# One residual block: S5 and LRU mixers, gated FFN, gated embedding

A Trainium2 kernel in Tile, and a series of changes to it. Each change is traced through the code, then its result is given.

The kernel normalises the input, transposes it to feature-major tiles, and splits activations and weights into a high and a low fp32r part, so each product of split operands is three PE matmuls accumulated in a PSUM bank. An S5 branch builds its tables on the chip, stores them in DRAM and runs as block matrices plus Vector-engine scans. An LRU branch does a convolution, two gates per direction and a forward and a backward scan. Both branches are joined in a residual `hres`, followed by a normed gated FFN, a gated per-layer embedding and a final norm. Tagged pools hand out slots in SBUF and PSUM, and the framework derives all semaphores from tile accesses.

## The inputs

The reference program's inputs, by name, type and shape:

~~~text
x: float32 [1, 1024, 1024]
p: float32 [1, 1, 1024, 256]
g_mix: float32 [1, 1024]
w_in: float32 [1, 1024, 5120]
s5_lambda_re: float32 [1, 2, 64, 64]
s5_lambda_im: float32 [1, 2, 64, 64]
s5_log_dt: float32 [1, 2, 64]
s5_b_re: float32 [1, 2, 64, 64, 16]
s5_b_im: float32 [1, 2, 64, 64, 16]
s5_c_re: float32 [1, 2, 64, 16, 64]
s5_c_im: float32 [1, 2, 64, 16, 64]
s5_d: float32 [1, 1024]
s5_glu_w: float32 [1, 1024, 1024]
s5_glu_b: float32 [1, 1024]
w_a_out: float32 [1, 1024, 1024]
lru_conv_w: float32 [1, 4, 1024]
lru_conv_b: float32 [1, 1024]
lru_wa: float32 [1, 2, 4, 256, 256]
lru_ba: float32 [1, 2, 1024]
lru_wx: float32 [1, 2, 4, 256, 256]
lru_bx: float32 [1, 2, 1024]
lru_a_logit: float32 [1, 2, 1024]
w_b_out: float32 [1, 1024, 1024]
w_o: float32 [1, 1024, 1024]
g_ffn: float32 [1, 1024]
w_ff_gate: float32 [1, 1024, 2816]
w_ff_up: float32 [1, 1024, 2816]
w_ff_down: float32 [1, 2816, 1024]
g_ple: float32 [1, 1024]
w_ple_gate: float32 [1, 1024, 1024]
w_ple_proj: float32 [1, 256, 1024]
g_final: float32 [1024]
~~~

## The kernel

This version passes the check below.

~~~python
import math
from contextlib import ExitStack
import concourse.bass as bass
import concourse.tile as tile
from concourse import mybir
from concourse.masks import make_identity
F32 = mybir.dt.float32
F32R = mybir.dt.float32r
I32 = mybir.dt.int32
AF = mybir.ActivationFunctionType
ALU = mybir.AluOpType
PSUM = bass.MemoryType.PSUM
DRAM = bass.MemoryType.DRAM
MUL, ADD, SUB, MAX, MIN = ALU.mult, ALU.add, ALU.subtract, ALU.max, ALU.min
S = 1024
D = 1024
KT = 8
EPS = 1e-6
MAGIC = 12582912.0
GELU_C = math.sqrt(2.0 / math.pi)
HID = 2816
NHID = HID // 128
O_T1, O_T2, O_LA, O_LB = 0, 64, 128, 192
O_B1, O_B2 = 256, 384
O_C0, O_S0 = 512, 640
O_K1, O_K2 = 768, 896
O_C1, O_S1 = 1024, 1088
O_R = 1152
TABW = 1168
def block_kernel(tc, a, out, dbg=None):
    nc = tc.nc
    V, A, T, G = nc.vector, nc.scalar, nc.tensor, nc.gpsimd
    dma = nc.sync.dma_start
    ctx = ExitStack()
    def hp():
        return tc.high_priority()
    cp = ctx.enter_context(tc.tile_pool(name="const", bufs=1))
    wp = ctx.enter_context(tc.tile_pool(name="wp", bufs=2))
    op = ctx.enter_context(tc.tile_pool(name="op", bufs=3))
    pm = ctx.enter_context(tc.tile_pool(name="pm", bufs=2, space=PSUM))
    pb = ctx.enter_context(tc.tile_pool(name="pb", bufs=2, space=PSUM))
    dp = ctx.enter_context(tc.tile_pool(name="dp", bufs=1, space=DRAM))
    def psm(name):
        return pm.tile([128, 1024], F32, name=name, tag="pm")
    def psb(name):
        return pb.tile([128, 1024], F32, name=name, tag="pb")
    def ot(name):
        return op.tile([128, 1024], F32, name=name, tag="o")
    def dram(name, shape):
        return dp.tile(shape, F32, name=name)
    def tap(name, ap):
        if dbg is not None and name in dbg:
            dma(dbg[name], ap)
    ident = cp.tile([128, 128], F32, name="ident")
    make_identity(nc, ident)
    ones = cp.tile([128, 128], F32, name="ones")
    G.memset(ones, 1.0)
    epsc = cp.tile([128, 1], F32, name="epsc")
    G.memset(epsc, EPS)
    hpi = cp.tile([128, 1], F32, name="hpi")
    G.memset(hpi, math.pi / 2)
    sgn = cp.tile([128, 1], F32, name="sgn")
    G.memset(sgn[0:64, :], 1.0)
    G.memset(sgn[64:128, :], -1.0)
    xap = a["x"][0].rearrange("(c j) d -> j c d", j=8)
    oap = out[0].rearrange("(c j) d -> j c d", j=8)
    xn_cm = tc.tile_pool(name="xn", bufs=1)
    xnp = xn_cm.__enter__()
    xh = [xnp.tile([128, S], F32R, name=f"xh{k}") for k in range(KT)]
    xl = [xnp.tile([128, S], F32R, name=f"xl{k}") for k in range(KT)]
    sp_cm = tc.tile_pool(name="sp", bufs=1)
    sp = sp_cm.__enter__()
    NS = 18
    def slot(name, dt=F32, shape=None):
        return sp.tile(shape or [128, 1024], dt, name=name, tag="s", bufs=NS)
    xt = []
    for j in range(8):
        t = slot(f"x{j}")
        dma(t, xap[j])
        xt.append(t)
    vrows = cp.tile([128, 128], F32, name="vrows")
    vec = cp.tile([128, 128], F32, name="vec")
    off = {}
    nr = 0
    for name, n in (("g_mix", 8), ("lru_conv_w", 32), ("lru_conv_b", 8), ("lru_ba", 16), ("lru_bx", 16),
                    ("lru_a_logit", 16), ("s5_glu_b", 8), ("g_ffn", 8), ("g_ple", 8)):
        off[name] = nr
        src = a[name]
        pat = {2: "a (r p) -> (a r) p", 3: "a b (r p) -> (a b r) p"}[len(src.shape)]
        dma(vrows[nr:nr + n, :], src.rearrange(pat, p=128))
        nr += n
    pv = psb("pv")
    T.transpose(pv[:, :nr], vrows[:nr, :], ident[:nr, :nr])
    V.tensor_copy(vec[:, :nr], pv[:, :nr])
    def vcol(name, i):
        return vec[:, off[name] + i:off[name] + i + 1]
    def vcols(name, n):
        return vec[:, off[name]:off[name] + n]
    ss = cp.tile([128, 8], F32, name="ss")
    rs = cp.tile([128, 8], F32, name="rs")
    for j in range(8):
        junk = ot("junk")
        A.activation(junk, xt[j], AF.Square, accum_out=ss[:, j:j + 1])
    for h in range(2):
        hs = slice(h * 4, h * 4 + 4)
        A.activation(rs[:, hs], ss[:, hs], AF.Sqrt, bias=epsc, scale=1.0 / D)
        V.reciprocal(rs[:, hs], rs[:, hs])
        for j in range(h * 4, h * 4 + 4):
            V.tensor_scalar(xt[j], xt[j], rs[:, j:j + 1], None, MUL)
        for k in range(KT):
            pt = (psb if k % 2 else psm)("ptx")
            for j in range(4):
                T.transpose(pt[:, j * 128:(j + 1) * 128], xt[h * 4 + j][:, k * 128:(k + 1) * 128], ident)
            cs = slice(h * 512, h * 512 + 512)
            A.activation(xh[k][:, cs], pt[:, :512], AF.Identity, scale=vcol("g_mix", k))
            V.scalar_tensor_tensor(xl[k][:, cs], pt[:, :512], vcol("g_mix", k), xh[k][:, cs].bitcast(F32), MUL, SUB)
    def split(st, shape, name, bh=2):
        wh = wp.tile(shape, F32R, name=f"wh_{name}", tag="wh", bufs=bh)
        wl = wp.tile(shape, F32R, name=f"wl_{name}", tag="wl", bufs=bh)
        A.copy(wh, st)
        V.tensor_sub(wl, st, wh.bitcast(F32))
        return wh, wl
    def wload(src, name):
        with hp():
            kk, n = src.shape[0] // 128, src.shape[1]
            st = wp.tile([128, kk, n], F32, name=f"ws_{name}", tag="ws", bufs=3)
            dma(st, src.rearrange("(k p) n -> p k n", p=128))
            return split(st, [128, kk, n], name)
    def gemm(ps, w, xhs, xls, ns=(0, 1), ms=slice(0, 128), pn=None, k0=0, first=True, last=True):
        wh, wl = w
        kk = len(xhs)
        tot = 3 * kk
        i = 0
        for k in range(kk):
            for ww, xx in ((wh, xhs[k]), (wh, xls[k]), (wl, xhs[k])):
                for n in ns:
                    q = n if pn is None else pn
                    T.matmul(ps[:, q * 512:(q + 1) * 512], ww[:, k0 + k, ms], xx[:, n * 512:(n + 1) * 512],
                             start=(first and i == 0), stop=(last and i == tot - 1))
                i += 1
    w_in = a["w_in"][0]
    ud = [dram(f"ud{b}", [128, 1024]) for b in range(8)]
    for h in range(2):
        wt = []
        for k2 in range(4):
            st = slot(f"uw{k2}", shape=[128, 2, 512])
            dma(st, w_in[k2 * 256:(k2 + 1) * 256, h * 512:(h + 1) * 512].rearrange("(k p) n -> p k n", p=128))
            wh = slot(f"uwh{k2}", F32R, [128, 2, 512])
            A.copy(wh, st)
            wl = slot(f"uwl{k2}", F32R, [128, 2, 512])
            V.tensor_sub(wl, st, wh.bitcast(F32))
            wt.append((wh, wl))
        ub = [slot(f"ub{b}", shape=[128, 8, 8, 16]) for b in range(4)]
        for j in range(8):
            ps = psm("psu")
            js = slice(j * 128, (j + 1) * 128)
            i = 0
            for k in range(KT):
                wh, wl = wt[k // 2]
                for xx, ww in ((xh[k], wh), (xh[k], wl), (xl[k], wh)):
                    T.matmul(ps[:, :512], xx[:, js], ww[:, k % 2, :], start=(i == 0), stop=(i == 23))
                    i += 1
            for b in range(4):
                A.copy(ub[b][:, :, j, :], ps[:, b * 128:(b + 1) * 128].rearrange("c (g h) -> c g h", g=8))
        for b in range(4):
            dma(ud[h * 4 + b], ub[b].rearrange("c g j h -> c (g j h)"))
            tap(f"u{h * 4 + b}", ub[b].rearrange("c g j h -> c (g j h)"))
    def exp_acc(y, x, t1, t2, ti):
        V.tensor_scalar(y, x, 88.0, -87.0, MIN, MAX)
        V.tensor_scalar(t1, y, 1.4426950408889634, MAGIC, MUL, ADD)
        V.tensor_scalar(t1, t1, MAGIC, None, SUB)
        V.scalar_tensor_tensor(y, t1, -0.693359375, y, MUL, ADD)
        V.scalar_tensor_tensor(y, t1, 2.12194440e-4, y, MUL, ADD)
        V.tensor_scalar(ti, t1, 8388608.0, 127.0 * 8388608.0, MUL, ADD)
        V.tensor_scalar(t2, y, 1.9875691500e-4, None, MUL)
        for c in (1.3981999507e-3, 8.3334519073e-3, 4.1665795894e-2, 1.6666665459e-1, 5.0000001201e-1):
            V.scalar_tensor_tensor(t2, t2, c, y, ADD, MUL)
        V.tensor_tensor(t2, t2, y, MUL)
        V.tensor_tensor(t2, t2, y, ADD)
        V.scalar_tensor_tensor(y, t2, 1.0, ti.bitcast(F32), ADD, MUL)
    tab = dram("tab", [16, 128, TABW])
    def prep(n, shape, name, dt=F32):
        t = slot(name, dt, [128, 1024])
        v = t[:, :n]
        if len(shape) == 2:
            v = v.rearrange("p (a b) -> p a b", a=shape[0])
        return v
    lam = prep(512, (8, 64), "lam")
    lr, li, dt, e1, den = lam[:, 0], lam[:, 1], lam[:, 2, 0:1], lam[:, 3], lam[:, 4]
    dma(lr, a["s5_lambda_re"].rearrange("a d g p -> (a d g) p"))
    dma(li, a["s5_lambda_im"].rearrange("a d g p -> (a d g) p"))
    dma(lam[:, 2, 1:2], a["s5_log_dt"].rearrange("a d (g o) -> (a d g) o", o=1))
    ti_ = prep(64, (64,), "ti_", I32)
    exp_acc(dt, lam[:, 2, 1:2], lam[:, 2, 2:3], lam[:, 2, 3:4], ti_[:, 0:1])
    ea = lam[:, 5]
    V.tensor_scalar(ea, lr, dt, None, MUL)
    A.activation(e1, ea, AF.Tanh, scale=0.5)
    V.tensor_scalar(den, e1, -1.0, 1.0, MUL, ADD)
    V.reciprocal(den, den)
    V.scalar_tensor_tensor(e1, e1, 2.0, den, MUL, MUL)
    mg = prep(512, (8, 64), "mg")
    exp_acc(mg[:, 0], ea, lam[:, 6], lam[:, 7], ti_)
    for t in range(1, 8):
        V.tensor_tensor(mg[:, t], mg[:, t - 1], mg[:, t - 1], MUL)
    ph = prep(704, (11, 64), "ph")
    V.tensor_scalar(ph[:, 1], li, dt, None, MUL)
    V.tensor_scalar(ph[:, 0], ph[:, 1], 0.5, None, MUL)
    for t in range(2, 11):
        V.tensor_scalar(ph[:, t], ph[:, 1], float(2 ** (t - 1)), None, MUL)
    nn = prep(704, (11, 64), "nn")
    C1 = 6.28125
    C2 = 1015.0 / 524288.0
    C3 = 2.0 * math.pi - C1 - C2
    V.tensor_scalar(nn, ph, 1.0 / (2.0 * math.pi), MAGIC, MUL, ADD)
    V.tensor_scalar(nn, nn, MAGIC, None, SUB)
    for c in (C1, C2, C3):
        V.scalar_tensor_tensor(ph, nn, -c, ph, MUL, ADD)
    V.tensor_scalar(ph, ph, 3.14159, -3.14159, MIN, MAX)
    sn = prep(704, (11, 64), "sn")
    cn = prep(704, (11, 64), "cn")
    V.scalar_tensor_tensor(nn, ph, -1.0, ph, MUL, MAX)
    A.activation(sn, ph, AF.Sin)
    A.activation(cn, nn, AF.Sin, bias=hpi, scale=-1.0)
    cu, su = cn[:, 1:11], sn[:, 1:11]
    tmp = prep(1024, (16, 64), "ptmp")
    def cmul(o_r, o_i, ar, ai, br, bi, t, neg=None):
        V.tensor_tensor(o_r, ar, br, MUL)
        V.tensor_tensor(t, ai, bi, MUL)
        V.tensor_tensor(o_r, o_r, t, SUB)
        V.tensor_tensor(o_i, ar, bi, MUL)
        V.tensor_tensor(t, ai, br, MUL)
        V.tensor_tensor(o_i, o_i, t, ADD)
    pw_r = prep(512, (8, 64), "pw_r")
    pw_i = prep(512, (8, 64), "pw_i")
    for t, k in ((0, 0), (1, 1), (2, 3), (3, 7)):
        V.tensor_tensor(pw_r[:, k], mg[:, t], cu[:, t], MUL)
        V.tensor_tensor(pw_i[:, k], mg[:, t], su[:, t], MUL)
    cmul(pw_r[:, 2], pw_i[:, 2], pw_r[:, 1], pw_i[:, 1], pw_r[:, 0], pw_i[:, 0], tmp[:, 0])
    def bk(x, n):
        return x.unsqueeze(1).to_broadcast([128, n, 64])
    cmul(pw_r[:, 4:7], pw_i[:, 4:7], pw_r[:, 0:3], pw_i[:, 0:3], bk(pw_r[:, 3], 3), bk(pw_i[:, 3], 3), tmp[:, 0:3])
    fr = prep(512, (8, 64), "fr")
    fi = prep(512, (8, 64), "fi")
    n_r, n_i, d2 = nn[:, 0], nn[:, 1], nn[:, 2]
    V.tensor_tensor(n_r, e1, cu[:, 0], MUL)
    V.tensor_tensor(n_i, sn[:, 0], sn[:, 0], MUL)
    V.scalar_tensor_tensor(n_r, n_i, -2.0, n_r, MUL, ADD)
    V.tensor_tensor(n_i, mg[:, 0], su[:, 0], MUL)
    V.tensor_tensor(d2, lr, lr, MUL)
    V.tensor_tensor(den, li, li, MUL)
    V.tensor_tensor(d2, d2, den, ADD)
    V.reciprocal(d2, d2)
    V.tensor_scalar(nn[:, 3], li, -1.0, None, MUL)
    cmul(nn[:, 4], nn[:, 5], n_r, n_i, lr, nn[:, 3], tmp[:, 0])
    V.tensor_tensor(fr[:, 0], nn[:, 4], d2, MUL)
    V.tensor_tensor(fi[:, 0], nn[:, 5], d2, MUL)
    cmul(fr[:, 1:8], fi[:, 1:8], pw_r[:, 0:7], pw_i[:, 0:7], bk(fr[:, 0], 7), bk(fi[:, 0], 7), tmp[:, 0:7])
    e0r = prep(1024, (16, 64), "e0r")
    e0i = prep(1024, (16, 64), "e0i")
    e1r = prep(512, (8, 64), "e1r")
    e1i = prep(512, (8, 64), "e1i")
    for er, ei, n, t0 in ((e0r, e0i, 4, 3), (e1r, e1i, 3, 7)):
        V.memset(er[:, 0], 1.0)
        V.memset(ei[:, 0], 0.0)
        V.tensor_copy(er[:, 1], cu[:, t0])
        V.tensor_copy(ei[:, 1], su[:, t0])
        for s_ in range(1, n):
            w = 2 ** s_
            cmul(er[:, w:2 * w], ei[:, w:2 * w], er[:, 0:w], ei[:, 0:w],
                 bk(cu[:, t0 + s_], w), bk(su[:, t0 + s_], w), tmp[:, 0:w])
    def transposed(dups, name):
        for q, dtile in enumerate(dups):
            ps = psb(f"pt_{name}")
            for k in range(8):
                T.transpose(ps[:, k * 128:(k + 1) * 128], dtile[:, k, :], ident)
            yield q, ps.rearrange("p (k d) -> p k d", k=8)
    def dup(src, s0, s1, name):
        t = slot(f"dup_{name}", shape=[128, 8, 128])
        A.mul(t[:, :, 0:64], src[0], s0)
        A.mul(t[:, :, 64:128], src[1], s1)
        return t
    def table8(src0, s0, src1, s1, rev, o, name):
        t = dup((src0, src1), s0, s1, name)
        ob = slot(f"tb_{name}", shape=[128, 16, 2, 4, 8])
        for q, ps in transposed([t], name):
            for d in range(2):
                src = ps[:, :, d * 64:(d + 1) * 64].rearrange("p k (b g) -> p b g k", b=16)
                dst = ob[:, :, d]
                if rev == d:
                    dst = dst[:, :, :, ::-1]
                A.copy(dst, src)
        dma(tab[:, :, o:o + 64].rearrange("b p n -> p b n"), ob.rearrange("p b d g k -> p b (d g k)"))
    def table16(dups, o, name):
        obs = [slot(f"tb_{name}{hh}", shape=[128, 8, 2, 4, 16]) for hh in range(2)]
        for q, ps in transposed(dups, name):
            for d in range(2):
                for hh in range(2):
                    src = ps[:, :, d * 64 + hh * 32:d * 64 + hh * 32 + 32].rearrange("p k (b g) -> p b g k", b=8)
                    A.copy(obs[hh][:, :, d, :, q * 8:(q + 1) * 8], src)
        for hh in range(2):
            dma(tab[hh * 8:hh * 8 + 8, :, o:o + 128].rearrange("b p n -> p b n"),
                obs[hh].rearrange("p b d g k -> p b (d g k)"))
    table8(fr, 1.0, fr, 1.0, 0, O_T1, "t1")
    table8(fi, -1.0, fi, 1.0, 0, O_T2, "t2")
    table8(pw_r, 1.0, pw_r, 1.0, 0, O_LA, "la")
    table8(pw_i, -1.0, pw_i, 1.0, 0, O_LB, "lb")
    br, bi = slot("br", shape=[128, 64, 16]), slot("bi", shape=[128, 64, 16])
    dma(br, a["s5_b_re"].rearrange("a d g p h -> (a d g) p h"))
    dma(bi, a["s5_b_im"].rearrange("a d g p h -> (a d g) p h"))
    bsrc = [[x[:, :, q * 8:(q + 1) * 8].rearrange("d p h -> d h p") for q in range(2)] for x in (br, bi)]
    table16([dup((bsrc[0][q], bsrc[1][q]), 1.0, 1.0, "b1") for q in range(2)], O_B1, "b1")
    table16([dup((bsrc[1][q], bsrc[0][q]), 1.0, 1.0, "b2") for q in range(2)], O_B2, "b2")
    table16([dup((e0r[:, q * 8:(q + 1) * 8],) * 2, 1.0, 1.0, "c0") for q in range(2)], O_C0, "c0")
    table16([dup((e0i[:, q * 8:(q + 1) * 8],) * 2, 1.0, -1.0, "s0") for q in range(2)], O_S0, "s0")
    table8(e1r, 1.0, e1r, 1.0, None, O_C1, "c1")
    table8(e1i, 1.0, e1i, -1.0, None, O_S1, "s1")
    rd = slot("rd", shape=[128, 8, 128])
    for q, t in ((0, 3), (1, 7)):
        A.copy(rd[:, q, 0:64], mg[:, t])
        A.copy(rd[:, q, 64:128], mg[:, t])
    ps = psb("ps_r")
    for q in range(2):
        T.transpose(ps[:, q * 128:(q + 1) * 128], rd[:, q, :], ident)
    ob = slot("tb_r", shape=[128, 16, 2, 2, 4])
    for q in range(2):
        A.copy(ob[:, :, q], ps[:, q * 128:(q + 1) * 128].rearrange("p (d b g) -> p b d g", d=2, b=16))
    dma(tab[:, :, O_R:O_R + 16].rearrange("b p n -> p b n"), ob[:, :, :, :, :].rearrange("p b q d g -> p b (q d g)")
        if True else None)
    cr, ci = slot("cr", shape=[128, 16, 64]), slot("ci", shape=[128, 16, 64])
    dma(cr, a["s5_c_re"].rearrange("a d (t g) h p -> (g h) (a d t) p", g=8))
    dma(ci, a["s5_c_im"].rearrange("a d (t g) h p -> (g h) (a d t) p", g=8))
    for (s0, s1), o, nm in (((cr, ci), O_K1, "k1"), ((ci, cr), O_K2, "k2")):
        obs = [slot(f"tb_{nm}{hh}", shape=[128, 8, 2, 4, 16]) for hh in range(2)]
        dups = [dup((s0[:, q * 8:(q + 1) * 8], s1[:, q * 8:(q + 1) * 8]), 1.0, 1.0, nm) for q in range(2)]
        for d, ps in transposed(dups, nm):
            for hh in range(2):
                src = ps[:, hh * 4:hh * 4 + 4, :].rearrange("p t (b n) -> p (t b) n", b=2)
                A.activation(obs[hh][:, :, d].rearrange("p b g h -> p b (g h)"), src, AF.Identity, scale=sgn)
        for hh in range(2):
            dma(tab[hh * 8:hh * 8 + 8, :, o:o + 128].rearrange("b p n -> p b n"),
                obs[hh].rearrange("p b d g k -> p b (d g k)"))
    drow = cp.tile([64, 16], F32, name="drow")
    dcol = cp.tile([16, 64], F32, name="dcol")
    dma(drow, a["s5_d"].rearrange("a (g h) -> (a g) h", h=16))
    ps = psb("ps_d")
    T.transpose(ps[:16, :64], drow, ident[:64, :64])
    V.tensor_copy(dcol, ps[:16, :64])
    gd = [dram(f"gd{b}", [128, 1024]) for b in range(8)]
    kkd = [dram(f"kk{b}", [15, 16, 64]) for b in range(16)]
    tp = ctx.enter_context(tc.tile_pool(name="tp", bufs=2)) if False else None
    tabp_cm = tc.tile_pool(name="tabp", bufs=2)
    tabp = tabp_cm.__enter__()
    def swap(dst, src):
        A.copy(dst[0:64], src[64:128])
        A.copy(dst[64:128], src[0:64])
    def s5_mats(hb):
        tb = tabp.tile([128, TABW], F32, name="tb", tag="tb", bufs=2)
        dma(tb, tab[hb])
        def v8(o):
            return tb[:, o:o + 64].rearrange("p (d k) -> p d k", d=8)
        def v16(o):
            return tb[:, o:o + 128].rearrange("p (d k) -> p d k", d=8)
        def gen(o1, o2, q1, q2, name):
            t = slot(name, shape=[128, 8, 8, 16])
            u = slot(name + "u", shape=[128, 8, 8, 16])
            for dst, o, q in ((t, o1, q1), (u, o2, q2)):
                V.tensor_tensor(dst, v8(o).unsqueeze(3).to_broadcast([128, 8, 8, 16]),
                                v16(q).unsqueeze(2).to_broadcast([128, 8, 8, 16]), MUL)
            V.tensor_tensor(t, t, u, ADD)
            return t
        t = gen(O_T1, O_T2, O_B1, O_B2, "mt")
        k1 = v16(O_K1)
        pk = psb("pk")
        for dg in range(8):
            T.matmul(pk[:, dg * 16:(dg + 1) * 16], t[:, dg].rearrange("p j h -> p (j h)"), k1[:, dg, :],
                     start=True, stop=True)
        for g in range(4):
            zs = pk[0:16, 512 + g * 16:512 + (g + 1) * 16]
            T.matmul(zs, t[:, g, 7, :], k1[:, g, :], start=True, stop=False)
            T.matmul(zs, t[:, 4 + g, 0, :], k1[:, 4 + g, :], start=False, stop=True)
        ks = tabp.tile([128, 256], F32, name="ks", tag="ks", bufs=2)
        A.copy(ks[:, 0:128], pk[:, 0:128])
        dd = ks[0:16, 192:256]
        V.tensor_tensor(dd.rearrange("p (g h) -> p g h", g=4),
                        ident[0:16, 0:16].unsqueeze(1).to_broadcast([16, 4, 16]),
                        dcol[:, hb * 4:hb * 4 + 4].unsqueeze(2).to_broadcast([16, 4, 16]), MUL)
        V.tensor_tensor(ks[0:16, 128:192], pk[0:16, 512:576], dd, ADD)
        kd = kkd[hb]
        dma(kd[0:7].rearrange("m h n -> (m h) n"), ks[0:112, 0:64])
        dma(kd[7], ks[0:16, 128:192])
        dma(kd[8:15].rearrange("m h n -> (m h) n"), ks[16:128, 64:128])
        m0 = slot("m0", shape=[128, 8, 4, 16])if False else tabp.tile([128, 8, 64], F32, name="m0", tag="m0", bufs=2)
        for j in range(8):
            dma(m0[j * 16:(j + 1) * 16], kd[j:j + 8].rearrange("m h n -> h m n"))
        pt = psb("pmi")
        for dg in range(8):
            T.transpose(pt[:, dg * 128:(dg + 1) * 128], t[:, dg].rearrange("p j h -> p (j h)"), ident)
        mi = slot("mi", shape=[128, 8, 128])
        A.copy(mi.rearrange("p d n -> p (d n)"), pt)
        mo = gen(O_LA, O_LB, O_K1, O_K2, "mo")
        return tb, m0, mi, mo
    def s5_main(hb, mats, yt):
        tb, m0, mi, mo = mats
        b, par = hb // 2, hb % 2
        ut = tabp.tile([128, 4, 128], F32, name="ut", tag="ut", bufs=2)
        dma(ut.rearrange("p g n -> p (g n)"), ud[b][:, par * 512:(par + 1) * 512])
        pu = psb("pu")
        for g in range(4):
            T.transpose(pu[:, g * 128:(g + 1) * 128], ut[:, g, :], ident)
        U = tabp.tile([128, 4, 128], F32, name="U", tag="U", bufs=2)
        A.copy(U.rearrange("p g n -> p (g n)"), pu[:, 0:512])
        pS = psb("pS")
        for d in range(2):
            for g in range(4):
                rhs = U[:, g, :] if d == 0 else U[:, g, ::-1]
                q = d * 4 + g
                T.matmul(pS[:, q * 128:(q + 1) * 128], mi[:, q, :], rhs, start=True, stop=True)
        sh = [128, 8, 8, 16]
        def e0(o):
            return tb[:, o:o + 128].rearrange("p (d k) -> p d k", d=8).unsqueeze(2).to_broadcast(sh)
        def v4(x):
            return x.rearrange("p (d a b) -> p d a b", d=8, a=8)
        def rot_mults(src, name):
            sw = slot(name + "sw")
            swap(sw, src)
            m1, m2 = slot(name + "a"), slot(name + "b")
            V.tensor_tensor(v4(m1), v4(src), e0(O_C0), MUL)
            V.tensor_tensor(v4(m2), v4(sw), e0(O_S0), MUL)
            return m1, m2
        bb, m2 = rot_mults(pS, "ri")
        V.tensor_tensor(bb, bb, m2, ADD)
        cr_ = tabp.tile([128, 640], F32, name="carry", tag="cr", bufs=2)
        dzf = slot("dzf")
        rt = tb[:, O_R:O_R + 8]
        r16 = tb[:, O_R + 8:O_R + 16]
        dz = dzf.rearrange("p (d a b) -> p d a b", d=8, a=8)
        G.memset(dz[:, :, :, 0], 0.0)
        A.copy(dz[:, :, :, 1:16], rt.unsqueeze(2).unsqueeze(3).to_broadcast([128, 8, 8, 15]))
        dz1 = cr_[:, 128:192].rearrange("p (d k) -> p d k", d=8)
        G.memset(dz1[:, :, 0:1], 0.0)
        A.copy(dz1[:, :, 1:8], r16.unsqueeze(2).to_broadcast([128, 8, 7]))
        Y = slot("Y")
        V.tensor_tensor_scan(Y, dzf, bb, 0.0, MUL, ADD)
        def c8(i):
            return cr_[:, 192 + i * 64:256 + i * 64].rearrange("p (d k) -> p d k", d=8)
        faf, kpf = cr_[:, 192 + 128:256 + 128], cr_[:, 192 + 192:256 + 192]
        F, Fs, fa, kp, kps, ka, kb = (c8(i) for i in range(7))
        c1 = tb[:, O_C1:O_C1 + 64].rearrange("p (d k) -> p d k", d=8)
        s1 = tb[:, O_S1:O_S1 + 64].rearrange("p (d k) -> p d k", d=8)
        A.copy(Fs[0:64], v4(Y)[64:128, :, :, 15])
        A.copy(Fs[64:128], v4(Y)[0:64, :, :, 15])
        V.tensor_tensor(fa, v4(Y)[:, :, :, 15], c1, MUL)
        V.tensor_tensor(F, Fs, s1, MUL)
        V.tensor_tensor(fa, fa, F, ADD)
        V.tensor_tensor_scan(kpf, cr_[:, 128:192], faf, 0.0, MUL, ADD)
        A.copy(kps[0:64], kp[64:128])
        A.copy(kps[64:128], kp[0:64])
        V.tensor_tensor(ka[:, :, 1:8], kp[:, :, 0:7], c1[:, :, 1:8], MUL)
        V.tensor_tensor(kb[:, :, 1:8], kps[:, :, 0:7], s1[:, :, 1:8], MUL)
        V.tensor_tensor(ka[:, :, 1:8], ka[:, :, 1:8], kb[:, :, 1:8], SUB)
        V.tensor_tensor(ka[:, :, 1:8], ka[:, :, 1:8], rt.unsqueeze(2).to_broadcast([128, 8, 7]), MUL)
        V.tensor_tensor(v4(bb)[:, :, 1:8, 0], v4(bb)[:, :, 1:8, 0], ka[:, :, 1:8], ADD)
        Y2 = slot("Y2")
        V.tensor_tensor_scan(Y2, dzf, bb, 0.0, MUL, ADD)
        xa, xb_ = rot_mults(Y2, "ro")
        X = slot("X", shape=[128, 8, 128])
        G.memset(X[:, 0:4, 0:1], 0.0)
        G.memset(X[:, 4:8, 127:128], 0.0)
        xa, xb_ = (v.rearrange("p (d c) -> p d c", d=8)[:, :, 0:127] for v in (xa, xb_))
        V.tensor_tensor(X[:, 0:4, 1:128], xa[:, 0:4], xb_[:, 0:4], SUB)
        V.tensor_tensor(X[:, 4:8, 126::-1], xa[:, 4:8], xb_[:, 4:8], SUB)
        py = psb("py")
        for g in range(4):
            o = py[:, g * 128:(g + 1) * 128]
            T.matmul(o, U[:, g, :], m0[:, :, g * 16:(g + 1) * 16], start=True, stop=False)
            T.matmul(o, X[:, g, :], mo[:, g].rearrange("p j h -> p (j h)"), start=False, stop=False)
            T.matmul(o, X[:, 4 + g, :], mo[:, 4 + g].rearrange("p j h -> p (j h)"), start=False, stop=True)
        A.copy(yt[:, ::-1, par * 4:par * 4 + 4, :].rearrange("c i g h -> c g i h"),
               py[:, 0:512].rearrange("c (g i h) -> c g i h", g=4, i=8))
    def gelu2(src, dst):
        A.activation(dst, src, AF.Square)
        V.tensor_scalar(dst, dst, 0.044715, 1.0, MUL, ADD)
        V.tensor_tensor(dst, dst, src, MUL)
        A.activation(dst, dst, AF.Tanh, scale=GELU_C)
        V.scalar_tensor_tensor(dst, dst, 1.0, src, ADD, MUL)
    def s5_pair(b):
        yt = slot("yt", shape=[128, 8, 8, 16])
        for par in range(2):
            hb = b * 2 + par
            s5_main(hb, mats[hb], yt)
            if hb + 2 < 16:
                mats[hb + 2] = s5_mats(hb + 2)
        py = psb("pyT")
        for i in range(8):
            T.transpose(py[:, i * 128:(i + 1) * 128], yt[:, i].rearrange("c g h -> c (g h)"), ident)
        g2 = slot("g2")
        gelu2(py, g2)
        dma(gd[b], g2)
        tap(f"g{b}", g2)
    mats = {}
    mats[0] = s5_mats(0)
    mats[1] = s5_mats(1)
    for b in range(8):
        s5_pair(b)
    xbd = [dram(f"xbd{f}", [128, 1024]) for f in range(8)]
    ggd = [dram(f"ggd{f}", [128, 1024]) for f in range(8)]
    mad = [dram(f"mad{f}", [128, 1024]) for f in range(8)]
    mbd = [dram(f"mbd{f}", [128, 1024]) for f in range(8)]
    def inproj(kind, f):
        col = {"x": 1024, "g": 2048, "a": 3072, "b": 4096}[kind] + f * 128
        w = wload(w_in[:, col:col + 128], f"in_{kind}{f}")
        ps = psm(f"pi_{kind}{f}")
        gemm(ps, w, xh, xl)
        with hp():
            o = ot(f"oi_{kind}{f}")
            if kind == "x":
                A.copy(o.rearrange("p (c j) -> p j c", j=8), ps.rearrange("p (j c) -> p j c", j=8))
                dma(xbd[f], o)
            elif kind == "g":
                gelu2(ps, o)
                dma(ggd[f], o)
            else:
                A.activation(o, ps, AF.Tanh, scale=0.5)
                dma((mad if kind == "a" else mbd)[f], o)
    for hd in range(4):
        inproj("x", 2 * hd)
        inproj("x", 2 * hd + 1)
        inproj("g", 2 * hd)
        inproj("g", 2 * hd + 1)
    for f in range(8):
        inproj("b", f)
    for f in range(8):
        inproj("a", f)
    lt = cp.tile([128, 160], F32, name="lt")
    lti = cp.tile([128, 16], I32, name="lti")
    al = vcols("lru_a_logit", 16)
    w0, w1, w2, w3, spt, sp2, spm4 = (lt[:, i * 16:(i + 1) * 16] for i in range(7))
    hba, hbx = lt[:, 112:128], lt[:, 128:144]
    V.scalar_tensor_tensor(w0, al, -1.0, al, MUL, MIN)
    exp_acc(w1, w0, w2, w3, lti)
    V.tensor_scalar(w2, w1, 2.0, None, ADD)
    V.reciprocal(w2, w2)
    V.tensor_tensor(w1, w1, w2, MUL)
    V.tensor_tensor(w2, w1, w1, MUL)
    V.tensor_scalar(w3, w2, 1.0 / 17.0, None, MUL)
    for n in (15, 13, 11, 9, 7, 5, 3):
        V.scalar_tensor_tensor(w3, w3, 1.0 / n, w2, ADD, MUL)
    V.scalar_tensor_tensor(w3, w3, 1.0, w1, ADD, MUL)
    V.tensor_scalar(w0, al, -1.0, 0.0, MUL, MAX)
    V.scalar_tensor_tensor(spt, w3, 2.0, w0, MUL, ADD)
    V.tensor_scalar(sp2, spt, 2.0, None, MUL)
    V.tensor_scalar(spm4, spt, -4.0, None, MUL)
    V.tensor_scalar(hba, vcols("lru_ba", 16), 0.5, None, MUL)
    V.tensor_scalar(hbx, vcols("lru_bx", 16), 0.5, None, MUL)
    ybd = [dram(f"ybd{f}", [128, 1024]) for f in range(8)]
    def lru_head(hd):
        xc, xch, xcl = [], [], []
        for f in (2 * hd, 2 * hd + 1):
            xb = slot("xb")
            dma(xb, xbd[f])
            c = slot("xc")
            def cw(k):
                return vcol("lru_conv_w", k * 8 + f)
            A.activation(c, xb, AF.Identity, bias=vcol("lru_conv_b", f), scale=cw(2))
            V.scalar_tensor_tensor(c[:, 2:], xb[:, :-2], cw(0), c[:, 2:], MUL, ADD)
            V.scalar_tensor_tensor(c[:, 1:], xb[:, :-1], cw(1), c[:, 1:], MUL, ADD)
            V.scalar_tensor_tensor(c[:, :-1], xb[:, 1:], cw(3), c[:, :-1], MUL, ADD)
            ch, cl = slot("xch", F32R), slot("xcl", F32R)
            A.copy(ch, c)
            V.tensor_sub(cl, c, ch.bitcast(F32))
            xc.append(c)
            xch.append(ch)
            xcl.append(cl)
        hs = [None, None]
        for d in range(2):
            with hp():
                st = wp.tile([128, 2, 2, 256], F32, name="ws_l", tag="ws", bufs=3)
                for q, nm in enumerate(("lru_wa", "lru_wx")):
                    dma(st[:, q], a[nm][0, d, hd].rearrange("(k p) n -> p k n", p=128))
                wh, wl = split(st, [128, 2, 2, 256], "l")
            for m in range(2):
                f = 2 * hd + m
                cc = d * 8 + f
                ms = slice(m * 128, (m + 1) * 128)
                th = []
                for q, bcol in ((0, hba), (1, hbx)):
                    ps = psb("pg")
                    gemm(ps, (wh[:, q], wl[:, q]), xch, xcl, ms=ms)
                    t = slot("tg")
                    A.activation(t, ps, AF.Tanh, bias=bcol[:, cc:cc + 1], scale=0.5)
                    th.append(t)
                tr, ti = th
                s = slot("ls")
                A.activation(s, tr, AF.Tanh, bias=sp2[:, cc:cc + 1], scale=sp2[:, cc:cc + 1])
                A.activation(tr, tr, AF.Exp, bias=spm4[:, cc:cc + 1], scale=spm4[:, cc:cc + 1])
                A.activation(tr, tr, AF.Identity, bias=ones[:, 0:1])
                z = slot("lz")
                V.scalar_tensor_tensor(z, s, 1.0, tr, ADD, MUL)
                V.scalar_tensor_tensor(z, z, 4.0, tr, SUB, MUL)
                V.tensor_scalar(tr, z, -0.5, -1.0, MUL, ADD)
                A.activation(s, s, AF.Sqrt, scale=1.0 / 16.0)
                V.scalar_tensor_tensor(ti, ti, 1.0, xc[m], ADD, MUL)
                V.tensor_tensor(ti, ti, s, MUL)
                V.scalar_tensor_tensor(ti, z, -1.0, ti, MUL, MUL)
                if d == 0:
                    h = slot("lh")
                    V.tensor_tensor_scan(h, tr, ti, 0.0, MUL, ADD)
                    hs[m] = h
                else:
                    V.tensor_tensor_scan(z[:, ::-1], tr[:, ::-1], ti[:, ::-1], 0.0, MUL, ADD)
                    V.tensor_tensor(hs[m], hs[m], z, ADD)
                    gg = slot("gg")
                    dma(gg, ggd[f])
                    V.scalar_tensor_tensor(gg.rearrange("p (j c) -> p j c", j=8),
                                           hs[m].rearrange("p (c j) -> p j c", j=8), 0.5,
                                           gg.rearrange("p (j c) -> p j c", j=8), MUL, MUL)
                    dma(ybd[f], gg)
                    tap(f"yb{f}", gg)
    for hd in range(4):
        lru_head(hd)
    tabp_cm.__exit__(None, None, None)
    sp_cm.__exit__(None, None, None)
    xn_cm.__exit__(None, None, None)
    ap_ = ctx.enter_context(tc.tile_pool(name="act", bufs=1, reuse_waits="tile"))
    NA = 38
    qp = ctx.enter_context(tc.tile_pool(name="qp", bufs=1, reuse_waits="tile"))
    def act(name, dt=F32, shape=None):
        return ap_.tile(shape or [128, 1024], dt, name=name, tag="a", bufs=NA)
    def load_split(src, name, scale=1.0):
        hs_, ls_ = [], []
        for k in range(8):
            with hp():
                t = ot(f"ld_{name}{k}")
                dma(t, src[k])
            h, l = act(f"{name}h{k}", F32R), act(f"{name}l{k}", F32R)
            A.mul(h, t, scale) if scale != 1.0 else A.copy(h, t)
            V.scalar_tensor_tensor(l, t, scale, h.bitcast(F32), MUL, SUB)
            hs_.append(h)
            ls_.append(l)
        return hs_, ls_
    ybh, ybl = load_split(ybd, "yb")
    mb = []
    for m in range(8):
        w = wload(a["w_b_out"][0][:, m * 128:(m + 1) * 128], f"bo{m}")
        ps = psm("pbo")
        gemm(ps, w, ybh, ybl)
        t = act("mb")
        with hp():
            dma(t, mbd[m])
            V.scalar_tensor_tensor(t, t, 1.0, ps, ADD, MUL)
        mb.append(t)
    gh, gl = load_split(gd, "ga", 0.5)
    hgb = cp.tile([128, 8], F32, name="hgb")
    V.tensor_scalar(hgb, vcols("s5_glu_b", 8), 0.5, None, MUL)
    yah, yal = [], []
    for m in range(8):
        w = wload(a["s5_glu_w"][0][:, m * 128:(m + 1) * 128], f"gl{m}")
        ps = psm("pgl")
        gemm(ps, w, gh, gl)
        h, l = act(f"yah{m}", F32R), act(f"yal{m}", F32R)
        with hp():
            t = ot("glt")
            A.activation(t, ps, AF.Tanh, bias=hgb[:, m:m + 1], scale=0.5)
            g = ot("glg")
            V.tensor_tensor(g, gh[m].bitcast(F32), gl[m].bitcast(F32), ADD)
            V.scalar_tensor_tensor(t, t, 1.0, g, ADD, MUL)
            A.mul(h, t, 0.5)
            V.scalar_tensor_tensor(l, t, 0.5, h.bitcast(F32), MUL, SUB)
        yah.append(h)
        yal.append(l)
    mh, ml = [], []
    for m in range(8):
        w = wload(a["w_a_out"][0][:, m * 128:(m + 1) * 128], f"ao{m}")
        ps = psm("pao")
        gemm(ps, w, yah, yal)
        h, l = act(f"mh{m}", F32R), act(f"ml{m}", F32R)
        with hp():
            t = ot("ta")
            dma(t, mad[m])
            V.scalar_tensor_tensor(t, t, 1.0, ps, ADD, MUL)
            V.tensor_tensor(t, t, mb[m], ADD)
            A.mul(h, t, 0.5)
            V.scalar_tensor_tensor(l, t, 0.5, h.bitcast(F32), MUL, SUB)
        mh.append(h)
        ml.append(l)
    hres = [act(f"h{m}") for m in range(8)]
    def norm_half(n, gname, vh, vl, acc):
        cs = slice(n * 512, n * 512 + 512)
        ps = psb("pss")
        T.matmul(ps[:, 0:512], ones, acc, start=True, stop=True)
        rb = qp.tile([128, 512], F32, name="rb", tag="rb", bufs=2)
        A.activation(rb, ps[:, 0:512], AF.Sqrt, bias=epsc, scale=1.0 / D)
        V.reciprocal(rb, rb)
        for k in range(8):
            t = qp.tile([128, 512], F32, name="vt", tag="vt", bufs=2)
            V.scalar_tensor_tensor(t, hres[k][:, cs], vcol(gname, k), rb, MUL, MUL)
            A.copy(vh[k][:, cs], t)
            V.tensor_sub(vl[k][:, cs], t, vh[k][:, cs].bitcast(F32))
    def sumsq(m, n, acc):
        cs = slice(n * 512, n * 512 + 512)
        if m == 0:
            A.activation(acc, hres[m][:, cs], AF.Square)
        else:
            q = qp.tile([128, 512], F32, name="sq", tag="vt", bufs=2)
            A.activation(q, hres[m][:, cs], AF.Square)
            V.tensor_tensor(acc, acc, q, ADD)
    vh = [act(f"vh{k}", F32R) for k in range(8)] if False else None
    accs = []
    for n in range(2):
        acc = qp.tile([128, 512], F32, name="acc", tag="acc", bufs=2)
        cs = slice(n * 512, n * 512 + 512)
        for m in range(8):
            w = wload(a["w_o"][0][:, m * 128:(m + 1) * 128], f"wo{n}{m}")
            with hp():
                xr = ot("xr")
                dma(xr[:, 0:512].rearrange("c (j d) -> c j d", j=4),
                    xap[n * 4:n * 4 + 4, :, m * 128:(m + 1) * 128].rearrange("j c d -> c j d"))
            pt = psb("pxr")
            for j in range(4):
                T.transpose(pt[:, j * 128:(j + 1) * 128], xr[:, j * 128:(j + 1) * 128], ident)
            A.copy(hres[m][:, cs], pt[:, 0:512])
            ps = psm("pwo")
            gemm(ps, w, mh, ml, ns=(n,), pn=0)
            V.tensor_tensor(hres[m][:, cs], hres[m][:, cs], ps[:, 0:512], ADD)
            sumsq(m, n, acc)
        accs.append(acc)
    vh = [act(f"vh{k}", F32R) for k in range(8)]
    vl = [act(f"vl{k}", F32R) for k in range(8)]
    for n in range(2):
        norm_half(n, "g_ffn", vh, vl, accs[n])
    for m in range(8):
        tap(f"h1_{m}", hres[m])
    wg, wu, wd = a["w_ff_gate"][0], a["w_ff_up"][0], a["w_ff_down"][0]
    blocks = [4, 4, 4, 4, 4, 2]
    h0 = 0
    for nb in blocks:
        fh, fl = [], []
        for ht in range(h0, h0 + nb):
            cs = slice(ht * 128, (ht + 1) * 128)
            w = wload(wg[:, cs], f"fg{ht}")
            pg = psm("pfg")
            gemm(pg, w, vh, vl)
            w = wload(wu[:, cs], f"fu{ht}")
            pu = psb("pfu")
            gemm(pu, w, vh, vl)
            h, l = act(f"fh{ht}", F32R), act(f"fl{ht}", F32R)
            t = ot("ft")
            A.activation(t, pg, AF.Tanh, scale=0.5)
            V.scalar_tensor_tensor(t, t, 1.0, pg, ADD, MUL)
            V.tensor_tensor(t, t, pu, MUL)
            A.mul(h, t, 0.5)
            V.scalar_tensor_tensor(l, t, 0.5, h.bitcast(F32), MUL, SUB)
            fh.append(h)
            fl.append(l)
        for m2 in range(4):
            w = wload(wd[h0 * 128:(h0 + nb) * 128, m2 * 256:(m2 + 1) * 256], f"fd{h0}_{m2}")
            for mm in range(2):
                m = m2 * 2 + mm
                ps = (psm if mm else psb)("pfd")
                gemm(ps, w, fh, fl, ms=slice(mm * 128, (mm + 1) * 128))
                V.tensor_tensor(hres[m], hres[m], ps, ADD)
        h0 += nb
    for m in range(8):
        tap(f"h2_{m}", hres[m])
    pth = [act(f"pth{k}", F32R) for k in range(2)]
    ptl = [act(f"ptl{k}", F32R) for k in range(2)]
    pap = a["p"][0, 0].rearrange("(c j) d -> j c d", j=8)
    prj = []
    for h in range(2):
        pt = ot("pin")
        dma(pt.rearrange("c (j d) -> c j d", j=4), pap[h * 4:h * 4 + 4].rearrange("j c d -> c j d"))
        ps = psb("ppt")
        for k in range(2):
            for j in range(4):
                T.transpose(ps[:, k * 512 + j * 128:k * 512 + (j + 1) * 128],
                            pt[:, j * 256 + k * 128:j * 256 + (k + 1) * 128], ident)
        for k in range(2):
            cs = slice(h * 512, h * 512 + 512)
            A.copy(pth[k][:, cs], ps[:, k * 512:(k + 1) * 512])
            V.tensor_sub(ptl[k][:, cs], ps[:, k * 512:(k + 1) * 512], pth[k][:, cs].bitcast(F32))
    for m in range(8):
        if m % 4 == 0:
            w = wload(a["w_ple_proj"][0][:, m * 128:m * 128 + 512], f"pp{m}")
        ps = psb("ppj")
        gemm(ps, w, pth, ptl, ms=slice((m % 4) * 128, (m % 4 + 1) * 128))
        t = act("prj")
        A.copy(t, ps)
        prj.append(t)
    uh = [act(f"uh{k}", F32R) for k in range(8)]
    ul = [act(f"ul{k}", F32R) for k in range(8)]
    gfb = act("gfb")
    dma(gfb, a["g_final"].partition_broadcast(128))
    fs = cp.tile([128, 16], F32, name="fs")
    for n in range(2):
        acc = qp.tile([128, 512], F32, name="acc", tag="acc", bufs=2)
        for m in range(8):
            sumsq(m, n, acc)
        norm_half(n, "g_ple", uh, ul, acc)
    for n in range(2):
        cs = slice(n * 512, n * 512 + 512)
        for m in range(8):
            w = wload(a["w_ple_gate"][0][:, m * 128:(m + 1) * 128], f"pg{n}{m}")
            ps = psm("ppg")
            gemm(ps, w, uh, ul, ns=(n,), pn=0)
            t = qp.tile([128, 512], F32, name="vt2", tag="vt", bufs=2)
            A.activation(t, ps[:, 0:512], AF.Tanh, scale=0.5)
            V.scalar_tensor_tensor(t, t, 1.0, prj[m][:, cs], ADD, MUL)
            V.scalar_tensor_tensor(hres[m][:, cs], t, 0.5, hres[m][:, cs], MUL, ADD)
        for j in range(n * 4, n * 4 + 4):
            ps = psb("pfin")
            for k in range(8):
                T.transpose(ps[:, k * 128:(k + 1) * 128], hres[k][:, j * 128:(j + 1) * 128], ident)
            o = ot("fo")
            A.activation(o, ps, AF.Square, accum_out=fs[:, j:j + 1])
            A.activation(fs[:, 8 + j:9 + j], fs[:, j:j + 1], AF.Sqrt, bias=epsc, scale=1.0 / D)
            V.reciprocal(fs[:, 8 + j:9 + j], fs[:, 8 + j:9 + j])
            V.scalar_tensor_tensor(o, ps, fs[:, 8 + j:9 + j], gfb, MUL, MUL)
            dma(oap[j], o)
    ctx.close()
_INS = ["x", "p", "g_mix", "w_in", "s5_lambda_re", "s5_lambda_im", "s5_log_dt", "s5_b_re", "s5_b_im", "s5_c_re",
        "s5_c_im", "s5_d", "s5_glu_w", "s5_glu_b", "w_a_out", "lru_conv_w", "lru_conv_b", "lru_wa", "lru_ba",
        "lru_wx", "lru_bx", "lru_a_logit", "w_b_out", "w_o", "g_ffn", "w_ff_gate", "w_ff_up", "w_ff_down",
        "g_ple", "w_ple_gate", "w_ple_proj", "g_final"]
def kernel(**inputs):
    import numpy as _np
    import concourse.bacc as _bacc
    from concourse.bass_utils import run_bass_kernel_spmd as _run
    nc = _bacc.Bacc("TRN2", target_bir_lowering=False, num_devices=1)
    arrays, args = {}, {}
    for name in _INS:
        v = _np.ascontiguousarray(inputs[name])
        arrays[f"in_{name}_dram"] = v
        args[name] = nc.dram_tensor(f"in_{name}_dram", v.shape, mybir.dt.from_np(v.dtype), kind="ExternalInput").ap()
    out = nc.dram_tensor("out_0_dram", (1, S, D), F32, kind="ExternalOutput").ap()
    with tile.TileContext(nc) as tc:
        block_kernel(tc, args, out)
    r = _run(nc, [arrays], core_ids=[0])
    return r.results[0]["out_0_dram"]
~~~

## The check

Each version is built for the chip and then run in the instruction-level simulator with its race detector on. The run must end, and the outputs must be finite and agree with the reference within bounds. A version can fail by a data race (a PSUM bank conflict among them), a semaphore race, a deadlock, NaN or inf, wrong values, a read of memory that it has not written, or a refusal by the build. The simulator fills memory that was never written with NaN and refuses most reads of bytes that still belong to an earlier tile. Tile gives a tile its slot at its first write; tiles of one tag take their slots in the order in which the code first writes them, while other ready work may be reordered; a deadlock over slots is found when the kernel is built.

## Change 1, to the kernel above

~~~diff
--- before.py
+++ after.py
@@ -50,7 +50,7 @@
         return dp.tile(shape, F32, name=name)
     def tap(name, ap):
         if dbg is not None and name in dbg:
-            dma(dbg[name], ap)
+            dma(dbg[name][:, :ap.shape[1]], ap)
     ident = cp.tile([128, 128], F32, name="ident")
     make_identity(nc, ident)
     ones = cp.tile([128, 128], F32, name="ones")
@@ -98,13 +98,21 @@
         return vec[:, off[name]:off[name] + n]
     ss = cp.tile([128, 8], F32, name="ss")
     rs = cp.tile([128, 8], F32, name="rs")
+    nt = cp.tile([128, 8], F32, name="nt")
+    def rstd_newton(y, sq, t):
+        V.reciprocal(y, y)
+        V.tensor_scalar(t, sq, 1.0 / D, EPS, MUL, ADD)
+        V.tensor_tensor(t, t, y, MUL)
+        V.tensor_tensor(t, t, y, MUL)
+        V.tensor_scalar(t, t, -0.5, 1.5, MUL, ADD)
+        V.tensor_tensor(y, y, t, MUL)
     for j in range(8):
         junk = ot("junk")
         A.activation(junk, xt[j], AF.Square, accum_out=ss[:, j:j + 1])
     for h in range(2):
         hs = slice(h * 4, h * 4 + 4)
         A.activation(rs[:, hs], ss[:, hs], AF.Sqrt, bias=epsc, scale=1.0 / D)
-        V.reciprocal(rs[:, hs], rs[:, hs])
+        rstd_newton(rs[:, hs], ss[:, hs], nt[:, hs])
         for j in range(h * 4, h * 4 + 4):
             V.tensor_scalar(xt[j], xt[j], rs[:, j:j + 1], None, MUL)
         for k in range(KT):
@@ -569,6 +577,7 @@
             A.copy(ch, c)
             V.tensor_sub(cl, c, ch.bitcast(F32))
             xc.append(c)
+            tap(f"xc{f}", c)
             xch.append(ch)
             xcl.append(cl)
         hs = [None, None]
@@ -597,11 +606,17 @@
                 z = slot("lz")
                 V.scalar_tensor_tensor(z, s, 1.0, tr, ADD, MUL)
                 V.scalar_tensor_tensor(z, z, 4.0, tr, SUB, MUL)
+                if m == 0:
+                    tap(f"ts{f}_{d}", s)
                 V.tensor_scalar(tr, z, -0.5, -1.0, MUL, ADD)
-                A.activation(s, s, AF.Sqrt, scale=1.0 / 16.0)
-                V.scalar_tensor_tensor(ti, ti, 1.0, xc[m], ADD, MUL)
+                if m == 0:
+                    tap(f"ta{f}_{d}", tr)
+                A.activation(s, s, AF.Sqrt, scale=0.25)
+                V.tensor_tensor(ti, ti, xc[m], MUL)
                 V.tensor_tensor(ti, ti, s, MUL)
                 V.scalar_tensor_tensor(ti, z, -1.0, ti, MUL, MUL)
+                if m == 0:
+                    tap(f"tb{f}_{d}", ti)
                 if d == 0:
                     h = slot("lh")
                     V.tensor_tensor_scan(h, tr, ti, 0.0, MUL, ADD)
@@ -687,10 +702,17 @@
     def norm_half(n, gname, vh, vl, acc):
         cs = slice(n * 512, n * 512 + 512)
         ps = psb("pss")
-        T.matmul(ps[:, 0:512], ones, acc, start=True, stop=True)
-        rb = qp.tile([128, 512], F32, name="rb", tag="rb", bufs=2)
-        A.activation(rb, ps[:, 0:512], AF.Sqrt, bias=epsc, scale=1.0 / D)
-        V.reciprocal(rb, rb)
+        for j in range(4):
+            T.matmul(ps[:, 512 + j:513 + j], acc[:, j * 128:(j + 1) * 128], ones[:, 0:1], start=True, stop=True)
+        sq = qp.tile([128, 12], F32, name="nsq", tag="nsq", bufs=2)
+        V.tensor_copy(sq[:, 0:4], ps[:, 512:516])
+        A.activation(sq[:, 4:8], sq[:, 0:4], AF.Sqrt, bias=epsc, scale=1.0 / D)
+        rstd_newton(sq[:, 4:8], sq[:, 0:4], sq[:, 8:12])
+        dg = qp.tile([128, 512], F32, name="dg", tag="rb", bufs=2)
+        for j in range(4):
+            V.tensor_scalar(dg[:, j * 128:(j + 1) * 128], ident, sq[:, 4 + j:5 + j], None, MUL)
+        rb = ps[:, 0:512]
+        T.matmul(rb, ones, dg, start=True, stop=True)
         for k in range(8):
             t = qp.tile([128, 512], F32, name="vt", tag="vt", bufs=2)
             V.scalar_tensor_tensor(t, hres[k][:, cs], vcol(gname, k), rb, MUL, MUL)
~~~

The change narrows `tap`'s target to the tile's width, adds `rstd_newton` for the first norm and `norm_half`, rebuilds `norm_half`'s broadcast as a matmul with a diagonal `dg`, and multiplies `ti` by `xc[m]` directly with the Sqrt scale at 0.25. Two things are to be checked: whether `ps` in `norm_half` holds each token's scale on every partition when read through `rb`, and whether `ti` holds the sigmoid gate when multiplied by `xc[m]`.

`T.matmul(ps[:, 512 + j:513 + j], acc[:, j * 128:(j + 1) * 128], ones[:, 0:1], start=True, stop=True)` contracts 128 feature partitions, so columns 512 to 515 hold one sum per token, on that token's partition. `rstd_newton` leaves the reciprocal root in `sq[:, 4:8]`, and each `dg` block carries it on its diagonal. The `ones` matmul adds 128 rows of which one is nonzero, so every partition of `rb` holds the token's scale. `rb` fills columns 0 to 511, one 2 KiB bank, apart from the sums.

The gate still comes from `A.activation(t, ps, AF.Tanh, bias=bcol[:, cc:cc + 1], scale=0.5)`, so `ti` is 2σ − 1, with σ the sigmoid. `V.tensor_tensor(ti, ti, xc[m], MUL)` adds no 1. With a the decay, `s` is (1 − a)/(1 + a), its root at scale 0.25 is sqrt(s)/2, and −`z` is 2(1 + a).

The product is (2σ − 1)·`xc[m]`·sqrt(1 − a²), where the recurrence needs σ. At σ = 0.5 the input vanishes and below that its sign flips. Both scans carry this into `ybd`, so the values are wrong.

Verdict: it gives wrong values.

Result: the version gave wrong values.

~~~text
output 0 (1, 1024, 1024): relative error 9.395e-01 (under 2e-2 is asked for); farthest at (0, 109, 193): -18.239595413208008 for 13.013813972473145
~~~

## Change 2, to the kernel above

This one passes the check and is taken as given; later changes start from it.

~~~diff
--- before.py
+++ after.py
@@ -98,6 +98,14 @@
         return vec[:, off[name]:off[name] + n]
     ss = cp.tile([128, 8], F32, name="ss")
     rs = cp.tile([128, 8], F32, name="rs")
+    nt = cp.tile([128, 8], F32, name="nt")
+    def rstd_newton(y, sq, t):
+        V.reciprocal(y, y)
+        V.tensor_scalar(t, sq, 1.0 / D, EPS, MUL, ADD)
+        V.tensor_tensor(t, t, y, MUL)
+        V.tensor_tensor(t, t, y, MUL)
+        V.tensor_scalar(t, t, -0.5, 1.5, MUL, ADD)
+        V.tensor_tensor(y, y, t, MUL)
     for j in range(8):
         junk = ot("junk")
         A.activation(junk, xt[j], AF.Square, accum_out=ss[:, j:j + 1])
~~~

## Change 3, on top of change 2

~~~diff
--- before.py
+++ after.py
@@ -50,7 +50,7 @@
         return dp.tile(shape, F32, name=name)
     def tap(name, ap):
         if dbg is not None and name in dbg:
-            dma(dbg[name], ap)
+            dma(dbg[name][:, :ap.shape[1]], ap)
     ident = cp.tile([128, 128], F32, name="ident")
     make_identity(nc, ident)
     ones = cp.tile([128, 128], F32, name="ones")
@@ -112,7 +112,7 @@
     for h in range(2):
         hs = slice(h * 4, h * 4 + 4)
         A.activation(rs[:, hs], ss[:, hs], AF.Sqrt, bias=epsc, scale=1.0 / D)
-        V.reciprocal(rs[:, hs], rs[:, hs])
+        rstd_newton(rs[:, hs], ss[:, hs], nt[:, hs])
         for j in range(h * 4, h * 4 + 4):
             V.tensor_scalar(xt[j], xt[j], rs[:, j:j + 1], None, MUL)
         for k in range(KT):
@@ -539,11 +539,10 @@
         inproj("b", f)
     for f in range(8):
         inproj("a", f)
-    lt = cp.tile([128, 160], F32, name="lt")
+    lt = cp.tile([128, 112], F32, name="lt")
     lti = cp.tile([128, 16], I32, name="lti")
     al = vcols("lru_a_logit", 16)
-    w0, w1, w2, w3, spt, sp2, spm4 = (lt[:, i * 16:(i + 1) * 16] for i in range(7))
-    hba, hbx = lt[:, 112:128], lt[:, 128:144]
+    w0, w1, w2, w3, spt, sp4, spm8 = (lt[:, i * 16:(i + 1) * 16] for i in range(7))
     V.scalar_tensor_tensor(w0, al, -1.0, al, MUL, MIN)
     exp_acc(w1, w0, w2, w3, lti)
     V.tensor_scalar(w2, w1, 2.0, None, ADD)
@@ -556,10 +555,9 @@
     V.scalar_tensor_tensor(w3, w3, 1.0, w1, ADD, MUL)
     V.tensor_scalar(w0, al, -1.0, 0.0, MUL, MAX)
     V.scalar_tensor_tensor(spt, w3, 2.0, w0, MUL, ADD)
-    V.tensor_scalar(sp2, spt, 2.0, None, MUL)
-    V.tensor_scalar(spm4, spt, -4.0, None, MUL)
-    V.tensor_scalar(hba, vcols("lru_ba", 16), 0.5, None, MUL)
-    V.tensor_scalar(hbx, vcols("lru_bx", 16), 0.5, None, MUL)
+    V.tensor_scalar(sp4, spt, 4.0, None, MUL)
+    V.tensor_scalar(spm8, spt, -8.0, None, MUL)
+    tap("lt", lt)
     ybd = [dram(f"ybd{f}", [128, 1024]) for f in range(8)]
     def lru_head(hd):
         xc, xch, xcl = [], [], []
@@ -577,6 +575,7 @@
             A.copy(ch, c)
             V.tensor_sub(cl, c, ch.bitcast(F32))
             xc.append(c)
+            tap(f"xc{f}", c)
             xch.append(ch)
             xcl.append(cl)
         hs = [None, None]
@@ -591,25 +590,34 @@
                 cc = d * 8 + f
                 ms = slice(m * 128, (m + 1) * 128)
                 th = []
-                for q, bcol in ((0, hba), (1, hbx)):
+                for q, bcol in ((0, "lru_ba"), (1, "lru_bx")):
                     ps = psb("pg")
                     gemm(ps, (wh[:, q], wl[:, q]), xch, xcl, ms=ms)
                     t = slot("tg")
-                    A.activation(t, ps, AF.Tanh, bias=bcol[:, cc:cc + 1], scale=0.5)
+                    A.activation(t, ps, AF.Sigmoid, bias=vcol(bcol, cc))
                     th.append(t)
                 tr, ti = th
+                if m == 0:
+                    tap(f"tr{f}_{d}", tr)
+                    tap(f"ti{f}_{d}", ti)
                 s = slot("ls")
-                A.activation(s, tr, AF.Tanh, bias=sp2[:, cc:cc + 1], scale=sp2[:, cc:cc + 1])
-                A.activation(tr, tr, AF.Exp, bias=spm4[:, cc:cc + 1], scale=spm4[:, cc:cc + 1])
+                A.activation(s, tr, AF.Tanh, scale=sp4[:, cc:cc + 1])
+                A.activation(tr, tr, AF.Exp, scale=spm8[:, cc:cc + 1])
                 A.activation(tr, tr, AF.Identity, bias=ones[:, 0:1])
                 z = slot("lz")
                 V.scalar_tensor_tensor(z, s, 1.0, tr, ADD, MUL)
                 V.scalar_tensor_tensor(z, z, 4.0, tr, SUB, MUL)
+                if m == 0:
+                    tap(f"ts{f}_{d}", s)
                 V.tensor_scalar(tr, z, -0.5, -1.0, MUL, ADD)
-                A.activation(s, s, AF.Sqrt, scale=1.0 / 16.0)
-                V.scalar_tensor_tensor(ti, ti, 1.0, xc[m], ADD, MUL)
+                if m == 0:
+                    tap(f"ta{f}_{d}", tr)
+                A.activation(s, s, AF.Sqrt, scale=0.25)
+                V.tensor_tensor(ti, ti, xc[m], MUL)
                 V.tensor_tensor(ti, ti, s, MUL)
                 V.scalar_tensor_tensor(ti, z, -1.0, ti, MUL, MUL)
+                if m == 0:
+                    tap(f"tb{f}_{d}", ti)
                 if d == 0:
                     h = slot("lh")
                     V.tensor_tensor_scan(h, tr, ti, 0.0, MUL, ADD)
@@ -695,10 +703,17 @@
     def norm_half(n, gname, vh, vl, acc):
         cs = slice(n * 512, n * 512 + 512)
         ps = psb("pss")
-        T.matmul(ps[:, 0:512], ones, acc, start=True, stop=True)
-        rb = qp.tile([128, 512], F32, name="rb", tag="rb", bufs=2)
-        A.activation(rb, ps[:, 0:512], AF.Sqrt, bias=epsc, scale=1.0 / D)
-        V.reciprocal(rb, rb)
+        for j in range(4):
+            T.matmul(ps[:, 512 + j:513 + j], acc[:, j * 128:(j + 1) * 128], ones[:, 0:1], start=True, stop=True)
+        sq = qp.tile([128, 12], F32, name="nsq", tag="nsq", bufs=2)
+        V.tensor_copy(sq[:, 0:4], ps[:, 512:516])
+        A.activation(sq[:, 4:8], sq[:, 0:4], AF.Sqrt, bias=epsc, scale=1.0 / D)
+        rstd_newton(sq[:, 4:8], sq[:, 0:4], sq[:, 8:12])
+        dg = qp.tile([128, 512], F32, name="dg", tag="rb", bufs=2)
+        for j in range(4):
+            V.tensor_scalar(dg[:, j * 128:(j + 1) * 128], ident, sq[:, 4 + j:5 + j], None, MUL)
+        rb = ps[:, 0:512]
+        T.matmul(rb, ones, dg, start=True, stop=True)
         for k in range(8):
             t = qp.tile([128, 512], F32, name="vt", tag="vt", bufs=2)
             V.scalar_tensor_tensor(t, hres[k][:, cs], vcol(gname, k), rb, MUL, MUL)
@@ -821,7 +836,7 @@
             o = ot("fo")
             A.activation(o, ps, AF.Square, accum_out=fs[:, j:j + 1])
             A.activation(fs[:, 8 + j:9 + j], fs[:, j:j + 1], AF.Sqrt, bias=epsc, scale=1.0 / D)
-            V.reciprocal(fs[:, 8 + j:9 + j], fs[:, 8 + j:9 + j])
+            rstd_newton(fs[:, 8 + j:9 + j], fs[:, j:j + 1], nt[:, j:j + 1])
             V.scalar_tensor_tensor(o, ps, fs[:, 8 + j:9 + j], gfb, MUL, MUL)
             dma(oap[j], o)
     ctx.close()
~~~

The change switches the LRU gates to Sigmoid with rescaled constants `sp4` and `spm8`, refines all reciprocal roots with `rstd_newton`, broadcasts `norm_half`'s scale through a diagonal `dg` matmul, and adds taps. Two things are to be checked: whether the factors on `s`, `tr` and `ti` together equal those of the tanh form, and whether `rb` in PSUM holds each token's scale on every partition while `norm_half` reads it.

With σ the sigmoid, the tanh form had t = 2σ − 1, so `sp2` gave 2·`spt`·(1 + t) = 4·`spt`·σ and `spm4` gave −8·`spt`·σ. `sp4` and `spm8` times σ give the same two arguments. With a the decay, `s` is (1 − a)/(1 + a) and −`z` is 2(1 + a). `ti` was 2σ·`xc[m]`·sqrt(s)/4·2(1 + a); it is now σ·`xc[m]`·sqrt(s)/2·2(1 + a). Both equal σ·`xc[m]`·sqrt(1 − a²). The seven 16-column slices fill `lt` at 112 columns.

The four one-column matmuls put each token's sum on its own partition, in columns 512 to 515. `dg` has the refined reciprocal root on four 128-wide diagonals, and `ones` times `dg` sums rows with one nonzero entry per column, so every partition of `rb` holds the scale. `rb` is columns 0 to 511, a full 2 KiB bank, so its `start=True` leaves the bank of the sums alone.

Each of the eight reads takes `hres[k]` from SBUF and only `rb` from PSUM. The `pb` slot is released after all its accessors, so no later `psb` tile overwrites `rb` before them.

Verdict: it passes the check.

Result: the version passed the check.

## Change 4, on top of change 2

~~~diff
--- before.py
+++ after.py
@@ -539,11 +539,10 @@
         inproj("b", f)
     for f in range(8):
         inproj("a", f)
-    lt = cp.tile([128, 160], F32, name="lt")
+    lt = cp.tile([128, 112], F32, name="lt")
     lti = cp.tile([128, 16], I32, name="lti")
     al = vcols("lru_a_logit", 16)
-    w0, w1, w2, w3, spt, sp2, spm4 = (lt[:, i * 16:(i + 1) * 16] for i in range(7))
-    hba, hbx = lt[:, 112:128], lt[:, 128:144]
+    w0, w1, w2, w3, spt, sp4, spm8 = (lt[:, i * 16:(i + 1) * 16] for i in range(7))
     V.scalar_tensor_tensor(w0, al, -1.0, al, MUL, MIN)
     exp_acc(w1, w0, w2, w3, lti)
     V.tensor_scalar(w2, w1, 2.0, None, ADD)
@@ -556,10 +555,9 @@
     V.scalar_tensor_tensor(w3, w3, 1.0, w1, ADD, MUL)
     V.tensor_scalar(w0, al, -1.0, 0.0, MUL, MAX)
     V.scalar_tensor_tensor(spt, w3, 2.0, w0, MUL, ADD)
-    V.tensor_scalar(sp2, spt, 2.0, None, MUL)
-    V.tensor_scalar(spm4, spt, -4.0, None, MUL)
-    V.tensor_scalar(hba, vcols("lru_ba", 16), 0.5, None, MUL)
-    V.tensor_scalar(hbx, vcols("lru_bx", 16), 0.5, None, MUL)
+    V.tensor_scalar(sp4, spt, 4.0, None, MUL)
+    V.tensor_scalar(spm8, spt, -8.0, None, MUL)
+    tap("lt", lt)
     ybd = [dram(f"ybd{f}", [128, 1024]) for f in range(8)]
     def lru_head(hd):
         xc, xch, xcl = [], [], []
@@ -591,16 +589,19 @@
                 cc = d * 8 + f
                 ms = slice(m * 128, (m + 1) * 128)
                 th = []
-                for q, bcol in ((0, hba), (1, hbx)):
+                for q, bcol in ((0, "lru_ba"), (1, "lru_bx")):
                     ps = psb("pg")
                     gemm(ps, (wh[:, q], wl[:, q]), xch, xcl, ms=ms)
                     t = slot("tg")
-                    A.activation(t, ps, AF.Tanh, bias=bcol[:, cc:cc + 1], scale=0.5)
+                    A.activation(t, ps, AF.Sigmoid, bias=vcol(bcol, cc))
                     th.append(t)
                 tr, ti = th
+                if m == 0:
+                    tap(f"tr{f}_{d}", tr)
+                    tap(f"ti{f}_{d}", ti)
                 s = slot("ls")
-                A.activation(s, tr, AF.Tanh, bias=sp2[:, cc:cc + 1], scale=sp2[:, cc:cc + 1])
-                A.activation(tr, tr, AF.Exp, bias=spm4[:, cc:cc + 1], scale=spm4[:, cc:cc + 1])
+                A.activation(s, tr, AF.Tanh, scale=sp4[:, cc:cc + 1])
+                A.activation(tr, tr, AF.Exp, scale=spm8[:, cc:cc + 1])
                 A.activation(tr, tr, AF.Identity, bias=ones[:, 0:1])
                 z = slot("lz")
                 V.scalar_tensor_tensor(z, s, 1.0, tr, ADD, MUL)
~~~

The change computes the LRU gates with Sigmoid on unscaled biases in place of Tanh on halved ones, replaces `sp2` and `spm4` with `sp4` and `spm8`, shrinks `lt`, and adds taps. Two things are to be checked: whether `s` and `tr` get the same decay arguments from `sp4` and `spm8`, and whether the later instructions on `ti` and the Sqrt scale fit a gate produced by Sigmoid.

With σ the sigmoid, `A.activation(t, ps, AF.Sigmoid, bias=vcol(bcol, cc))` yields σ itself, where the Tanh on halved arguments yielded t = 2σ − 1. The old arguments were 2·`spt`·(1 + t) = 4·`spt`·σ for `s` and −4·`spt`·(1 + t) = −8·`spt`·σ for `tr`. `sp4` is 4·`spt` and `spm8` is −8·`spt`, and each multiplies σ without a bias, so both arguments are unchanged. Seven slices of 16 columns fit `lt` exactly.

`ti` now holds σ, yet `V.scalar_tensor_tensor(ti, ti, 1.0, xc[m], ADD, MUL)` still adds 1, giving (1 + σ)·`xc[m]`. With a the decay, `s` is (1 − a)/(1 + a); `AF.Sqrt, scale=1.0 / 16.0` turns it into sqrt(s)/4, and −`z` is 2(1 + a).

The product is ((1 + σ)/2)·`xc[m]`·sqrt(1 − a²) in place of σ·`xc[m]`·sqrt(1 − a²). A gate of 0.5 acts as 0.75, and a closed gate still passes one half. Both scans accumulate this input, `hs[m]` goes into `ybd`, and the wrong branch reaches every output row.

Verdict: it gives wrong values.

Result: the version gave wrong values.

~~~text
output 0 (1, 1024, 1024): relative error 5.634e-01 (under 2e-2 is asked for); farthest at (0, 536, 69): -18.071714401245117 for 4.373879909515381
~~~
